# A change to a kernel

A Trainium2 kernel in Tile. Each change is traced through the code before it is run; then its result is given, and at the end why.

## The inputs

From the reference program:

~~~python
D_MODEL = 1024
BATCH = 1
SEQ = 1024
DEPTH = 2
GRID_W = 64
CTX_LEN = 256
N_MIXERS = 2
EPS = 1e-6
S5_GC = 16
S5_G = D_MODEL // S5_GC
S5_P = 64
MLA_H = 16
MLA_NOPE = 64
MLA_ROPE = 32
MLA_V = 64
MLA_QL = D_MODEL // 2
MLA_KVL = D_MODEL // 4
MLA_QK = MLA_NOPE + MLA_ROPE
ROPE_BASE = 10000.0
Q_BLOCK = 128
FFN_HIDDEN = ((8 * D_MODEL + 3 * 256 - 1) // (3 * 256)) * 256
kernel_name = 'hybrid_s5_mla_adaln_prefix_trunk'
_drawn_inputs = setup_inputs
def setup_inputs(seed: int = 0) -> dict:
    key = jax.random.key(seed)
    ks = iter(jax.random.split(key, 64))
    f32 = jnp.float32
    D = D_MODEL
    NA = (DEPTH + 1) // 2
    NB = DEPTH // 2
    def nrm(shape, scale):
        return jax.random.normal(next(ks), shape, f32) * scale
    n = jnp.arange(S5_P, dtype=f32)
    return {
        'x': nrm((BATCH, SEQ, D), 1.0),
        'c': nrm((BATCH, D), 1.0),
        'ctx': nrm((BATCH, CTX_LEN, D), 1.0),
        'c_ctx': nrm((D,), 1.0),
        'mod_w': nrm((DEPTH, D, 6 * D), 0.5 * D ** -0.5),
        'mod_b': nrm((DEPTH, 6 * D), 0.02),
        'norm_mix': 1.0 + nrm((DEPTH, D), 0.02),
        'norm_ffn': 1.0 + nrm((DEPTH, D), 0.02),
        'ffn_w_in': nrm((DEPTH, D, 2 * FFN_HIDDEN), D ** -0.5),
        'ffn_w_out': nrm((DEPTH, FFN_HIDDEN, D), FFN_HIDDEN ** -0.5),
        's5_w_in': nrm((NA, D, D), D ** -0.5),
        's5_A_re': -0.5 + nrm((NA, 2, S5_G, S5_P), 0.01),
        's5_A_im': math.pi * n + nrm((NA, 2, S5_G, S5_P), 0.01),
        's5_log_step': jax.random.uniform(next(ks), (NA, 2, S5_G), f32, math.log(1e-3), math.log(1e-1)),
        's5_B_re': nrm((NA, 2, S5_G, S5_P, S5_GC), (2 * S5_GC) ** -0.5),
        's5_B_im': nrm((NA, 2, S5_G, S5_P, S5_GC), (2 * S5_GC) ** -0.5),
        's5_C_re': nrm((NA, 2, S5_G, S5_GC, S5_P), S5_P ** -0.5),
        's5_C_im': nrm((NA, 2, S5_G, S5_GC, S5_P), S5_P ** -0.5),
        's5_D': nrm((NA, D), 1.0),
        's5_w_glu': nrm((NA, D, 2 * D), D ** -0.5),
        's5_w_out': nrm((NA, D, D), D ** -0.5),
        'mla_w_in': nrm((NB, D, MLA_QL + MLA_KVL + MLA_ROPE), D ** -0.5),
        'mla_q_a_norm': 1.0 + nrm((NB, MLA_QL), 0.02),
        'mla_kv_a_norm': 1.0 + nrm((NB, MLA_KVL), 0.02),
        'mla_w_q_b': nrm((NB, MLA_QL, MLA_H * MLA_QK), MLA_QL ** -0.5),
        'mla_w_kv_b': nrm((NB, MLA_KVL, MLA_H * (MLA_NOPE + MLA_V)), MLA_KVL ** -0.5),
        'mla_q_norm': 1.0 + nrm((NB, MLA_QK), 0.02),
        'mla_k_norm': 1.0 + nrm((NB, MLA_QK), 0.02),
        'mla_w_o': nrm((NB, MLA_H * MLA_V, D), (MLA_H * MLA_V) ** -0.5),
    }
def setup_inputs(seed=0):
    import zlib
    import numpy as np
    out = dict(_drawn_inputs(seed))
    spreads = {}
    factors = {'ctx': 7.948,
     'c_ctx': 3.31,
     'norm_mix': 8.0,
     'norm_ffn': 6.52,
     's5_A_re': 8.0,
     's5_A_im': 3.028,
     's5_log_step': 3.649,
     's5_B_re': 4.44,
     's5_B_im': 4.391,
     's5_C_re': 4.298,
     's5_C_im': 4.118,
     'mla_q_a_norm': 8.0,
     'mla_kv_a_norm': 8.0,
     'mla_w_q_b': 2.831,
     'mla_q_norm': 8.0,
     'mla_k_norm': 8.0}
    for name, (base, spread) in spreads.items():
        noise = np.random.default_rng([zlib.crc32(name.encode()), seed]).standard_normal(out[name].shape)
        drawn = base * np.exp(spread * noise) if base else spread * noise
        out[name] = __import__('jax').numpy.asarray(drawn.astype(out[name].dtype))
    for name, factor in factors.items():
        out[name] = (out[name] * factor).astype(out[name].dtype)
    return out
~~~

## The kernel

This version passes the check below. Parts that the changes do not touch are left out, as marked.

~~~python
import math
import numpy as np
import concourse.bass as bass
import concourse.tile as tile
from concourse import mybir
F32 = mybir.dt.float32
F32R = mybir.dt.float32r
I32 = mybir.dt.int32
AF = mybir.ActivationFunctionType
ALU = mybir.AluOpType
AX = mybir.AxisListType
PSUM = bass.MemoryType.PSUM
DRAM = bass.MemoryType.DRAM
D = 1024
SEQ = 1024
CTX = 256
TB = 8
JC = CTX // TB
JL = SEQ // TB
J = JC + JL
TOK = CTX + SEQ
HID = 2816
NH = HID // 128
G = 64
P = 64
C16 = 16
HEADS = 16
QK = 96
EPS = 1e-6
GRID_W = 64
ROPE = 32
ROPE_BASE = 10000.0
MAGIC = 12582912.0
TWO_PI_DOWN = 6.283185
# ... lines 35 to 38 left out
SCALE = QK ** -0.5
def _units(w):
    k, n = w.shape
    return np.ascontiguousarray(
        w.reshape(k // 128, 128, n // 128, 128).transpose(2, 1, 0, 3)).reshape(n // 128, 128, k)
def _swap_index():
    i = np.arange(ROPE).reshape(2, 2, ROPE // 4)
    return i[:, ::-1].reshape(-1)
def _rope_rows():
    half = ROPE // 2
    n = np.arange(SEQ)
    row = (n // GRID_W).astype(np.float32)
    col = (n % GRID_W).astype(np.float32)
    inv = np.float32(ROPE_BASE) ** (-np.arange(0, half, 2, dtype=np.float32) / np.float32(half))
    ang = np.stack([row[:, None] * inv, col[:, None] * inv], axis=1).astype(np.float32)
    cos, sin = np.cos(ang), np.sin(ang)
    c = np.stack([cos, cos], axis=2).reshape(SEQ, ROPE).T
    s = np.stack([-sin, sin], axis=2).reshape(SEQ, ROPE).T
    order = (8 * np.arange(JL)[None, :] + np.arange(TB)[:, None]).reshape(-1)
    return c[:, order].astype(np.float32), s[:, order].astype(np.float32)
def _constants():
    k = {}
    k["ident"] = np.eye(128, dtype=np.float32)
    idx = np.zeros((128, J), np.float32)
    j = np.arange(J)
    idx[:64] = j
    idx[64:] = np.where(j < JC, JC - 1 - j, J - 1 + JC - j)
    k["idx"] = idx
    dm = np.zeros((128, C16), np.float32)
    for p in range(128):
        if p % 32 < 16:
            dm[p, p % 32] = 1.0
    k["dmask"] = dm
    c, s = _rope_rows()
    one = np.ones((64, SEQ), np.float32)
    k["tq"] = np.stack([np.concatenate([one, c, s]), np.concatenate([c, s, one])], axis=1).reshape(128, 2 * SEQ)
    tk = np.concatenate([c, s, c, s])
    tc_ = np.concatenate([np.ones((ROPE, CTX)), np.zeros((ROPE, CTX))] * 2).astype(np.float32)
    k["tk"] = np.concatenate([tc_, tk], axis=1).astype(np.float32)
    r = np.arange(128)
    m = np.ones((128, 2 * 128), np.float32)
    m[:, 0:128] = ((r[:, None] < 64) & (r[:, None] % 32 == r[None, :] % 32))
    k["sel"] = m
    qs = np.zeros((128, 8), np.float32)
    qs[:96, 0] = 1.0
    qs[:32, 1] = 1.0
    qs[64:, 1] = 1.0
    qs[:64, 2] = 1.0
    qs[64:, 3] = 1.0
    qs[:32, 4] = 1.0
    k["rsel"] = qs
    return k
def _prepare(inp):
# ... lines 92 to 99 left out
    o["cT"] = cc.reshape(2, 8, 128).transpose(2, 1, 0).reshape(128, 16)
    mw = a["mod_w"]
    o["mw0"] = mw[0][:, :2048].reshape(8, 128, 4, 512).transpose(2, 1, 0, 3).reshape(4, 128, 4096)
    o["mt0"] = mw[0][:, 2048:].T.reshape(32, 128, D)
    o["mt1"] = mw[1].T.reshape(48, 128, D)
    o["modb"] = a["mod_b"].reshape(2, 48, 128).transpose(2, 0, 1).reshape(128, 96)
# ... lines 106 to 113 left out
    o["are"] = a["s5_A_re"][0].transpose(0, 2, 1).reshape(128, G)
    o["aim"] = a["s5_A_im"][0].transpose(0, 2, 1).reshape(128, G)
    o["ls"] = np.repeat(a["s5_log_step"][0][:, None, :], P, axis=1).reshape(128, G)
    o["bre"] = a["s5_B_re"][0].transpose(0, 2, 1, 3).reshape(128, G * C16)
    o["bim"] = a["s5_B_im"][0].transpose(0, 2, 1, 3).reshape(128, G * C16)
    o["cre"] = a["s5_C_re"][0].transpose(0, 3, 1, 2).reshape(128, G * C16)
    o["cim"] = a["s5_C_im"][0].transpose(0, 3, 1, 2).reshape(128, G * C16)
    dk = np.zeros((4, 32, 16), np.float32)
    dk[:, :16, :] = a["s5_D"][0].reshape(16, 4, 16).transpose(1, 2, 0)
    o["dk"] = dk.reshape(128, 16)
    w = a["mla_w_in"][0]
    sw = _swap_index()
# ... lines 126 to 149 left out
def trunk(tc, I, out, dbg=None):
    nc = tc.nc
    dbg = dbg or {}
    V, S, Q, T = nc.vector, nc.scalar, nc.gpsimd, nc.tensor
    dma = nc.sync.dma_start
    def mul(o, a, b, e=V):
        e.tensor_tensor(o, a, b, op=ALU.mult)
    def add(o, a, b, e=V):
        e.tensor_tensor(o, a, b, op=ALU.add)
    def sub(o, a, b, e=V):
        e.tensor_tensor(o, a, b, op=ALU.subtract)
    def ts(o, a, s1, s2, o0, o1, e=V):
        e.tensor_scalar(o, a, s1, s2, op0=o0, op1=o1)
    def copy(o, a):
        S.activation(o, a, AF.Copy)
    def split(h, l, x):
        S.activation(h, x, AF.Copy)
        V.tensor_tensor(l, x, h.bitcast(F32), op=ALU.subtract)
    opened = []
    def pool(name, bufs=1, side="left", space=None):
        kw = {} if space is None else {"space": space}
        cm = tc.tile_pool(name=name, bufs=bufs, side=side, reuse_waits="tile", **kw)
        p = cm.__enter__()
        opened.append((p, cm))
        return p
    def close(*ps):
        for p in ps:
            i = [k for k, (q, _) in enumerate(opened) if q is p][0]
            opened.pop(i)[1].__exit__(None, None, None)
    cp = pool("root")
    wp = pool("w", 3)
    dcm = tc.tile_pool(name="dr", bufs=1, space=DRAM)
    dp = dcm.__enter__()
    pp = None
    def psA():
        return pp.tile([128, 2, 512], F32, name="psA", tag="psA", bufs=2)
    def psB(n=4):
        return pp.tile([128, 512], F32, name="psB", tag="psB", bufs=n)
    def load_w(ap, n):
        raw = wp.tile([128, 1024], F32, name="wr", tag="wr")
        h = wp.tile([128, 1024], F32R, name="wh", tag="wh")
        l = wp.tile([128, 1024], F32R, name="wl", tag="wl")
        dma(raw[:, :n * 128], ap)
        split(h[:, :n * 128], l[:, :n * 128], raw[:, :n * 128])
        return h, l
    def mm3(outs, w, xs, nk):
        h, l = w
        for k in range(nk):
            wk = slice(k * 128, k * 128 + 128)
            for i, (ww, part) in enumerate(((l, 0), (h, 1), (h, 0))):
                for n, o in enumerate(outs):
                    T.matmul(o, ww[:, wk], xs(k, n)[part],
                             start=(k == 0 and i == 0), stop=(k == nk - 1 and i == 2))
    def const(name, w, p=cp):
        t = p.tile([128, w], F32, name=name)
        dma(t, I[name])
        return t
    ident = const("ident", 128)
    sel = const("sel", 256)
    ones = sel[:, 128:256]
    modb = const("modb", 96)
# ... lines 211 to 213 left out
    eps = cp.tile([128, 1], F32, name="eps")
    V.memset(eps, EPS)
    hpi = cp.tile([128, 1], F32, name="hpi")
    V.memset(hpi, math.pi / 2)
    magic = cp.tile([128, 1], F32, name="magic")
    V.memset(magic, MAGIC)
    modv = [cp.tile([128, 48, 2], F32, name=f"mod{l}") for l in range(2)]
    amul = cp.tile([128, 4, 8, 2], F32, name="amul")
    def mod_bias(l, i0, i1):
        add(modv[l][:, i0:i1, :], modv[l][:, i0:i1, :],
            modb[:, l * 48 + i0:l * 48 + i1, None].to_broadcast([128, i1 - i0, 2]))
    def mod_gain(l, half):
        i = (1 if half == 0 else 4) * 8
        n = 2 * l + half
        V.scalar_tensor_tensor(amul[:, n], modv[l][:, i:i + 8, :], 1.0,
                               gn[:, n * 8:n * 8 + 8, None].to_broadcast([128, 8, 2]),
                               op0=ALU.add, op1=ALU.mult)
    def mshift(l, half, ft, v):
        return modv[l][:, (0 if half == 0 else 24) + ft, v:v + 1]
    def mgate(l, half, ft, v):
        return modv[l][:, (16 if half == 0 else 40) + ft, v:v + 1]
    def rstd_of(p, sq_fns, dim, ncol, nsub, pst):
        acc = p.tile([128, ncol], F32, name="acc", tag="nacc", bufs=1)
        for i, f in enumerate(sq_fns):
            if i == 0:
                f(acc)
            else:
                sq = p.tile([128, ncol], F32, name="sq", tag="ns", bufs=3)
                f(sq)
                add(acc, acc, sq)
        pt = pst()
        w = ncol // nsub
        for n in range(nsub):
            T.matmul(pt[:, n, :w], ones, acc[:, n * w:n * w + w], start=True, stop=True)
        r = p.tile([128, ncol], F32, name="rst", tag="nr", bufs=1)
        S.activation(acc.rearrange("p (n w) -> p n w", n=nsub), pt[:, :nsub, :w], AF.Sqrt,
                     bias=eps, scale=1.0 / dim)
        V.reciprocal(r, acc)
        return r
    def modnorm(p, xs, ncol, nsub, ranges, l, half, outs, pst, shape=lambda t: t):
        def sqf(x):
            return lambda o: S.activation(shape(o), x, AF.Square)
        r = rstd_of(p, [sqf(x) for x in xs], D, ncol, nsub, pst)
        for ft in range(8):
            t = p.tile([128, ncol], F32, name="nt", tag="ns", bufs=3)
            mul(shape(t), xs[ft], shape(r))
            for view, v in ranges:
                ts(view(t), view(t), amul[:, 2 * l + half, ft, v:v + 1], mshift(l, half, ft, v),
                   ALU.mult, ALU.add)
            o = outs(ft)
            split(o[:, 0, :ncol], o[:, 1, :ncol], t)
    def mixed(t):
        return t.rearrange("p (t j) -> p t j", j=J)
    R0 = ((lambda t: mixed(t)[:, :, 0:JC], 1), (lambda t: mixed(t)[:, :, JC:J], 0))
    RL = ((lambda t: t, 0),)
    RC = ((lambda t: t, 1),)
    def hl_of(tiles, w):
        return lambda k, n: (tiles[k][:, 0, n * w:n * w + w], tiles[k][:, 1, n * w:n * w + w])
    ubd = [dp.tile([128, TOK], F32, name=f"ub{f}") for f in range(8)]
    ybd = [dp.tile([128, TOK], F32, name=f"yb{f}") for f in range(8)]
    ktd = [dp.tile([8, 32, 240], F32, name=f"kd{f}") for f in range(8)]
    xld = dp.tile([128, 8, SEQ], F32, name="xld")
    qd = dp.tile([HEADS, 2, 128, 2, 512], F32, name="qd")
    kd = dp.tile([HEADS, 128, 2, TOK], F32, name="kdr")
    vd = dp.tile([HEADS, 128, 10, 128], F32, name="vd")
    rkd = dp.tile([10, HEADS, 128], F32, name="rkd")
    rsd = dp.tile([HEADS, SEQ], F32, name="rsd")
    od = dp.tile([HEADS, 2, 128, 512], F32, name="od")
    pp = pool("ps0", 4, space=PSUM)
    sp = pool("s5p")
    r8 = sp.tile([128, G], F32, name="r8")
    f8 = sp.tile([128, G], F32, name="f8")
    bp = [sp.tile([128, TB, G], F32, name=n) for n in ("bpr", "bpi")]
    cpw = [sp.tile([128, TB, G], F32, name=n) for n in ("cpr", "cpi")]
    bbr = sp.tile([128, G + 1, C16], F32, name="bbr")
    bbi = sp.tile([128, G + 1, C16], F32, name="bbi")
    ccr = sp.tile([128, G, C16], F32, name="ccr")
    cni = sp.tile([128, G, C16], F32, name="cni")
    def frac(o, y, n):
        ts(n, y, MAGIC, MAGIC, ALU.add, ALU.subtract)
        sub(o, y, n)
    def trig(c, s, f, a, sign=1.0):
        S.activation(a, f, AF.Abs)
        S.activation(s, f, AF.Sin, scale=sign * TWO_PI_DOWN)
        S.activation(c, a, AF.Sin, scale=-TWO_PI_DOWN, bias=hpi)
    def mod_first(st):
        cT = st.tile([128, 8, 2], F32, name="cT")
        dma(cT.rearrange("p a b -> p (a b)"), I["cT"])
        S.activation(cT, cT, AF.Silu)
        m2 = st.tile([2, 2048], F32, name="m2")
        for n in range(4):
            pt = psB()
            for k in range(8):
                if k % 4 == 0:
                    mw = st.tile([128, 4, 512], F32, name="mw", bufs=3)
                    dma(mw.rearrange("p a b -> p (a b)"), I["mw0"][n][:, k * 512:k * 512 + 2048])
                T.matmul(pt[0:2, :], cT[:, k, :], mw[:, k % 4, :], start=k == 0, stop=k == 7)
            copy(m2[:, n * 512:n * 512 + 512], pt[0:2, :])
        pt = psB()
        for i in range(16):
            T.transpose(pt[:, 2 * i:2 * i + 2], m2[0:2, i * 128:i * 128 + 128], ident[0:2, 0:2])
        add(modv[0][:, 0:16, :], pt[:, :32].rearrange("p (a b) -> p a b", b=2),
            modb[:, 0:16, None].to_broadcast([128, 16, 2]))
        mod_gain(0, 0)
    def discretise(st):
        W = G
        def small(name, dt=F32):
            return st.tile([128, W], dt, name=name)
        are, aim, ls = small("are"), small("aim"), small("ls")
# ... lines 323 to 327 left out
        def tanh_exp(o, x):
            S.activation(t1, x, AF.Tanh, scale=0.5)
            ts(t2, t1, -1.0, 1.0, ALU.mult, ALU.add)
            V.reciprocal(t2, t2)
            ts(t1, t1, 1.0, 1.0, ALU.mult, ALU.add)
            mul(o, t1, t2)
# ... lines 334 to 353 left out
        pr = st.tile([128, 9, W], F32, name="pr")
        pi = st.tile([128, 9, W], F32, name="pi")
# ... lines 356 to 366 left out
        m1 = st.tile([128, 8, W], F32, name="m1")
        m3_ = st.tile([128, 8, W], F32, name="m3")
# ... lines 369 to 379 left out
        qr = st.tile([128, 8, W], F32, name="qr")
        qi = st.tile([128, 8, W], F32, name="qi")
# ... lines 382 to 389 left out
        for o, x in zip(bp, (qr, qi)):
            V.tensor_copy(o[0:64], x[0:64, ::-1, :])
            S.activation(o[64:128], x[64:128], AF.Copy)
        for o, x in zip(cpw, (pr, pi)):
            S.activation(o[0:64], x[0:64, 1:9], AF.Copy)
            V.tensor_copy(o[64:128], x[64:128, 8:0:-1, :])
        den, cr, ci, li = small("den"), small("cr"), small("ci"), aim
        mul(den, la, la)
        mul(t1, li, li)
# ... lines 399 to 411 left out
        gh = G // 2
        for g0 in (0, gh):
            bre = st.tile([128, gh, C16], F32, name="bre")
            bim = st.tile([128, gh, C16], F32, name="bim")
            tb = st.tile([128, gh, C16], F32, name="tb")
# ... lines 417 to 429 left out
        S.activation(cni, cni, AF.Copy, scale=-1.0)
    hp = pool("s5h", 8, "right")
    st = pool("st")
    def w_in_chunk(c, xc):
        h = []
        def outs(ft):
            o = hp.tile([128, 2, 640], F32R, name="h")
            h.append(o)
            return o
        modnorm(st, [xc[:, f] for f in range(8)], 640, 2, R0, 0, 0, outs, psA)
        return h
    def w_in_mm(c, h):
        for m in range(8):
            w = load_w(I["swi"][m], 8)
            pt = psA()
            mm3([pt[:, 0, :320], pt[:, 1, :320]], w, hl_of(h, 320), 8)
            ut = hp.tile([128, 640], F32, name="ut", bufs=2)
            copy(ut.rearrange("p (n w) -> p n w", n=2), pt[:, :, :320])
            dma(ubd[m][:, c * 640:c * 640 + 640], ut)
    def load_x(c):
        x = st.tile([128, 8, 640], F32, name="xc", bufs=1)
        for f in range(0, 8, 2):
            dma(x[:, f:f + 2], I["xT"][:, f:f + 2, c * 640:c * 640 + 640])
        return x
    x = load_x(0)
    mod_first(st)
    h = w_in_chunk(0, x)
    discretise(st)
    w_in_mm(0, h)
    h = w_in_chunk(1, load_x(1))
    w_in_mm(1, h)
    close(st, hp)
    idx = const("idx", J, sp)
    dmask = const("dmask", C16, sp)
    dk = const("dk", 16, sp)
    gp = pool("gr", 2)
    def stacks(g0):
        sh = [128, 4, TB, C16]
        def pw(t):
            return t.rearrange("p t g -> p g t")[:, g0:g0 + 4, :, None].to_broadcast(sh)
        def cf(t):
            return t[:, g0:g0 + 4, None, :].to_broadcast(sh)
        def one(name, p0, x0, p1, x1, sg, e, nb):
            a = gp.tile(sh, F32, name=name, tag=name, bufs=nb)
            u = gp.tile(sh, F32, name="su", tag="su" + ("v" if e is V else "q"), bufs=1)
            mul(a, pw(p0), cf(x0), e)
            mul(u, pw(p1), cf(x1), e)
            e.tensor_tensor(a, a, u, op=sg)
            return a
# ... lines 479 to 482 left out
        bt = []
        for x_, n in ((br_, "btr"), (bi_, "bti")):
# ... lines 485 to 487 left out
            b = gp.tile([128, 512], F32, name=n, tag=n, bufs=3)
            copy(b, pt)
            bt.append(b)
        crf = cr_.rearrange("p g t c -> p g (t c)")
        cmf = cm_.rearrange("p g t c -> p g (t c)")
        pt, pt2 = psB(), psB()
        pairs = ((bbr, crf, ccr), (bbi, cmf, cni))
        for s in range(4):
            g = g0 + s
            for lo, hi, oc, cc_ in ((0, 128, 112, None), (0, 64, 128, 0), (64, 128, 0, 16)):
                for i, (bb, cx, c0) in enumerate(pairs):
                    lh = bb[lo:hi, g:g + 2, :].rearrange("p a b -> p (a b)")
                    rh = c0[:, g, :] if cc_ is None else cx[lo:hi, s, cc_:cc_ + 112]
                    o = (pt2 if oc == 128 else pt)[32 * s:32 * s + 32]
                    T.matmul(o[:, oc:oc + (16 if cc_ is None else 112)], lh, rh,
                             start=i == 0, stop=i == 1, tile_position=(lo, 32 * s))
        kt = gp.tile([128, 240], F32, name="kt")
        copy(kt[:, 0:128], pt[:, 0:128])
        copy(kt[:, 128:240], pt2[:, 128:240])
        V.scalar_tensor_tensor(kt[:, 112:128], dmask, dk[:, g0 // 4:g0 // 4 + 1], kt[:, 112:128],
                               op0=ALU.mult, op1=ALU.add)
        dma(ktd[g0 // 8][g0 % 8:g0 % 8 + 4].rearrange("s c k -> (s c) k"), kt)
        return bt, crf, cmf
    def tables(g0):
        ty = gp.tile([128, 4, J], F32, name="ty", bufs=1)
        tn = gp.tile([128, 4, J], F32, name="tn", bufs=1)
        tcs = gp.tile([128, 4, J], F32, name="tcs")
        tsn = gp.tile([128, 4, J], F32, name="tsn")
        for i in range(4):
            S.activation(ty[:, i], idx, AF.Copy, scale=f8[:, g0 + i:g0 + i + 1])
        S.activation(tn, ty, AF.Identity, bias=magic)
        V.scalar_tensor_tensor(ty, tn, MAGIC, ty, op0=ALU.subtract, op1=ALU.subtract)
        trig(tcs, tsn, ty, tn, -1.0)
        return tcs, tsn
    sh4 = [128, 2, 2, J]
    def pair_a(g0, i0, stk, tab, ug):
        bt, crf, cmf = stk
        va = psA()
        for i in range(2):
            s = i0 + i
            for part in range(2):
                T.matmul(va[:, i, part * J:part * J + J], bt[part][:, s * 128:s * 128 + 128],
                         ug[:, (g0 + s) % 8], start=True, stop=True)
        vv = va[:, :, :2 * J].rearrange("p g (r j) -> p g r j", r=2)
        cb = tab[0][:, i0:i0 + 2]
        sb = tab[1][:, i0:i0 + 2]
        pc = gp.tile(sh4, F32, name="pc", bufs=2)
        pq = gp.tile(sh4, F32, name="pq", bufs=2)
        mul(pc, vv, cb[:, :, None, :].to_broadcast(sh4))
        mul(pq, vv, sb[:, :, None, :].to_broadcast(sh4))
        w = gp.tile([128, 2, 2, J + 1], F32, name="ww", bufs=3)
        add(w[:, 0, :, :J], pc[:, :, 0], pq[:, :, 1], Q)
        sub(w[:, 1, :, :J], pc[:, :, 1], pq[:, :, 0], Q)
        S.activation(w[64:128, :, :, J:J + 1], w[64:128, :, :, 0:1], AF.Copy)
        z = gp.tile(sh4, F32, name="zz", bufs=3)
        Q.memset(z[0:64, :, :, 0:1], 0.0)
        Q.memset(z[64:128, :, :, JC - 1:JC], 0.0)
        for part in range(2):
            for i in range(2):
                g = g0 + i0 + i
                def scan(o, x_, lo, n, init):
                    V.tensor_tensor_scan(o, r8[lo:lo + 64, g:g + 1].to_broadcast([64, n]), x_,
                                         init, op0=ALU.mult, op1=ALU.add)
                zf, zb = z[0:64, part, i], z[64:128, part, i]
                wf, wb = w[0:64, part, i], w[64:128, part, i]
                scan(zf[:, 1:J], wf[:, 0:J - 1], 0, J - 1, 0.0)
                scan(zb[:, 0:JC - 1][:, ::-1], wb[:, 1:JC][:, ::-1], 64, JC - 1, 0.0)
                scan(zb[:, JC:J][:, ::-1], wb[:, JC + 1:J + 1][:, ::-1], 64, JL, zb[:, 0:1])
        qc = gp.tile(sh4, F32, name="qc", bufs=2)
        qs = gp.tile(sh4, F32, name="qs", bufs=2)
        mul(qc, z, cb[:, None].to_broadcast(sh4))
        mul(qs, z, sb[:, None].to_broadcast(sh4))
        hs = gp.tile(sh4, F32, name="hs", bufs=3)
        sub(hs[:, 0], qc[:, 0], qs[:, 1], Q)
        add(hs[:, 1], qc[:, 1], qs[:, 0], Q)
        return hs
    def pair_b(g0, i0, stk, hs, ug, mt, gy):
        bt, crf, cmf = stk
        py = psB()
        for i in range(2):
            s = i0 + i
            gl = (g0 + s) % 8
            o = py[:, i * J:i * J + J]
            T.matmul(o, mt[:, gl], ug[:, gl], start=True, stop=False)
            T.matmul(o, crf[:, s], hs[:, 0, i], start=False, stop=False)
            T.matmul(o, cmf[:, s], hs[:, 1, i], start=False, stop=True)
        gl = (g0 + i0) % 8
        S.activation(gy[:, gl:gl + 2], py[:, :2 * J].rearrange("p (g j) -> p g j", g=2), AF.Gelu_apprx_tanh)
    for ft in range(8):
        ug = gp.tile([128, 8, J], F32, name="ug")
# ... lines 578 to 580 left out
        gy = gp.tile([128, 8, J], F32, name="gy")
        stk = [stacks(ft * 8), stacks(ft * 8 + 4)]
        mt = gp.tile([128, 8, 128], F32, name="mt")
# ... lines 584 to 594 left out
    xp = pool("x0")
    x = xp.tile([128, 8, TOK], F32, name="x")
    hl = pool("hl0", 17)
    s0 = pool("s0")
    sbc = s0.tile([128, 2, 1024], F32, name="sbc")
# ... lines 600 to 602 left out
    def mod_row(l, i, vecs=(0, 1)):
        w = wp.tile([128, 1024], F32, name="wr", tag="wr")
        dma(w, I["mt0"][i - 16] if l == 0 else I["mt1"][i])
        for v in vecs:
            scr = s0.tile([128, 1024], F32, name="scr", tag="scr", bufs=1)
            V.scalar_tensor_tensor(scr, w, 1.0, sbc[:, v, :], op0=ALU.mult, op1=ALU.mult,
                                   accum_out=modv[l][:, i, v:v + 1])
    def hlt():
        return hl.tile([128, 2, 640], F32R, name="hl", tag="hl")
    for f in range(8):
        dma(x[:, f], I["xT"][:, f])
    def resid0(m, pv, c0, half):
        for n in range(2):
            for v, js in ((1, slice(0, JC)), (0, slice(JC, J))):
                xv = mixed(x[:, m, c0 + n * 320:c0 + n * 320 + 320])[:, :, js]
                V.scalar_tensor_tensor(xv, mixed(pv[:, n])[:, :, js], mgate(0, half, m, v), xv,
                                       op0=ALU.mult, op1=ALU.add)
    def halves(t):
        return t.rearrange("p (n w) -> p n w", n=2)
    for c in range(2):
        c0 = c * 640
        gyt = []
        for ft in range(8):
            raw = s0.tile([128, 4, J], F32, name="gr", tag="gr", bufs=2)
# ... lines 627 to 633 left out
        for m in range(8):
# ... lines 635 to 640 left out
            sg = s0.tile([128, 2, 320], F32, name="sg", tag="sg", bufs=2)
# ... lines 642 to 659 left out
    if dbg.get("stop") == 2:
        dma(dbg["x"], x)
        return
    def ffn(p, hlt, l, h, nsub, w, resid_to, groups, pst, extra=lambda i: None):
        def hidden(i):
            pts = []
            for m in (i, NH + i):
                wt = load_w(I[f"fi{l}"][m], 8)
                pt = pst()
                mm3([pt[:, n, :w] for n in range(nsub)], wt, hl_of(h, w), 8)
                pts.append(pt[:, :nsub, :w])
            sg = p.tile([128, nsub, w], F32, name="sg", tag="sg", bufs=2)
            S.activation(sg, pts[0], AF.Silu)
            mul(sg, pts[1], sg)
            o = hlt()
            split(o[:, 0].rearrange("p (n w) -> p n w", n=nsub),
                  o[:, 1].rearrange("p (n w) -> p n w", n=nsub), sg)
            extra(i)
            return o
        def project(i0, tiles):
            n_ = len(tiles)
            for m in range(8):
                wt = load_w(I[f"fo{l}"][m][:, i0 * 128:(i0 + n_) * 128], n_)
                pt = pst()
                mm3([pt[:, n, :w] for n in range(nsub)], wt, hl_of(tiles, w), n_)
                resid_to(m, pt[:, :nsub, :w], i0 + n_ == NH)
        i0 = 0
        pend = None
        for gsz in groups:
            tiles = [hidden(i0)]
            if pend:
                project(*pend)
            for i in range(1, gsz):
                tiles.append(hidden(i0 + i))
            pend = (i0, tiles)
            i0 += gsz
        project(*pend)
    for c in range(2):
        h = []
        def houts(ft):
            o = hlt()
            h.append(o)
            return o
# ... lines 703 to 722 left out
    if dbg.get("stop") == 3:
        dma(dbg["x"], x)
        return
# ... lines 726 to 729 left out
    pp = pool("ps1", 8, space=PSUM)
    def psN():
        return psB(8).rearrange("p (n w) -> p n w", n=1)
    qa = pool("qa", 1, "right")
    scq = cp.tile([128, HEADS, 8], F32, name="scq")
    rsum = cp.tile([128, HEADS, 8], F32, name="rsum")
    qan = [qa.tile([128, 2, SEQ], F32R, name=f"qan{k}") for k in range(4)]
    ckn = qa.tile([128, 2, 2, TOK], F32R, name="ckn")
    krot = qa.tile([128, TOK], F32, name="krot")
    pess = qa.tile([128, 10], F32, name="pess")
# ... lines 740 to 742 left out
    for ci_, (c0, ncol) in enumerate(((0, 256), (256, 512), (768, 512))):
        nt = TB if ci_ == 0 else 4
        h = []
        def houts(ft):
            o = mp.tile([128, 2, 512], F32R, name="hm", tag="hm", bufs=9)
            h.append(o)
            return o
# ... lines 750 to 755 left out
        def proj(m):
            wt = load_w(I["wi"][m], 8)
            pt = psB(8)
            mm3([pt[:, :ncol]], wt, lambda k, n: (h[k][:, 0, :ncol], h[k][:, 1, :ncol]), 8)
            return pt[:, :ncol]
        def low_rank(ms, dim, g0, dst):
            raws = []
            for m in ms:
                pt = proj(m)
                t = mp.tile([128, 512], F32, name="lr", tag="lr", bufs=5)[:, :ncol]
                copy(t, pt)
                raws.append(t)
            r = rstd_of(mp, [(lambda o, t=t: S.activation(o, t, AF.Square)) for t in raws], dim, ncol, 1, psN)
            for i, t in enumerate(raws):
                V.scalar_tensor_tensor(t, t, gm[:, g0 + i:g0 + i + 1], r, op0=ALU.mult, op1=ALU.mult)
                split(*dst(i), t)
        low_rank((4, 5), 256, 8, lambda i: (ckn[:, i, 0, c0:c0 + ncol], ckn[:, i, 1, c0:c0 + ncol]))
        pt = proj(6)
        sq = mp.tile([128, 512], F32, name="sq", tag="ns", bufs=3)[:, :ncol]
        S.activation(sq, pt, AF.Square)
        pk = mp.tile([128, 512], F32, name="lr", tag="lr", bufs=5)[:, :ncol]
# ... lines 777 to 789 left out
    tq = mp.tile([128, 2, SEQ], F32, name="tq")
    dma(tq.rearrange("p a b -> p (a b)"), I["tq"])
    kss = mp.tile([128, 10, HEADS], F32, name="kss")
    kraw = []
    for hp_ in range(8):
        wt = load_w(I["wk"][hp_], 2)
        kr = mp.tile([128, TOK], F32, name=f"kraw{hp_}")
        kraw.append(kr)
        pss = psB(8)
        for c0, ncol in ((0, 512), (512, 512), (1024, 256)):
# ... lines 800 to 803 left out
            sq = mp.tile([128, 512], F32, name="sq", tag="sq", bufs=3)
# ... lines 805 to 810 left out
    S.activation(kss, kss, AF.Sqrt, bias=eps, scale=1.0 / QK)
    V.reciprocal(kss, kss)
    rt = mp.tile([128, 2, 128], F32, name="rt")
    ksf = kss.rearrange("p a b -> p (a b)")
    pt = psB(8)
# ... lines 816 to 821 left out
    def values_proj(hg):
        wt = load_w(I["wv"][hg], 4)
        vt = mp.tile([128, 10, 4, 128], F32R, name="vt", bufs=1)
# ... lines 825 to 837 left out
    def keys_out(hp_):
        rb = mp.tile([128, TOK], F32, name="rb", bufs=1)
        rw = mp.tile([128, TOK], F32, name="rw", bufs=1)
# ... lines 841 to 848 left out
        for lo, t in ((0, rb), (64, rw)):
            o = mp.tile([128, 2, TOK], F32R, name="ko", bufs=1)
# ... lines 851 to 854 left out
    def queries_out(hd):
# ... lines 856 to 858 left out
        for hf in range(2):
# ... lines 860 to 862 left out
            sq = mp.tile([128, 512], F32, name="sq", tag="sq", bufs=3)
            S.activation(sq, pt, AF.Square)
            qf = mp.tile([128, 512], F32, name="qf", bufs=2)
            V.scalar_tensor_tensor(qf, pt, gm[:, par:par + 1], tq[:, par, cs_], op0=ALU.mult, op1=ALU.mult)
            qt = mp.tile([128, 2, 512], F32R, name="qt", bufs=2)
# ... lines 868 to 879 left out
    S.activation(scq, scq, AF.Sqrt, bias=eps, scale=1.0 / QK)
# ... lines 881 to 884 left out
    pp = pool("ps2", 2, space=PSUM)
    at = pool("at")
    kv = {}
    def load_kv(hd):
        kt = at.tile([128, 2, TOK], F32R, name="kt", bufs=2)
        dma(kt.bitcast(F32), kd[hd])
        vt = at.tile([128, 10, 128], F32R, name="vt", bufs=2)
        dma(vt.bitcast(F32), vd[hd])
        kv[hd] = kt, vt
    def scores(hd, i, qt):
        kt = kv[hd][0]
        pa = pp.tile([128, 3, 512], F32, name="psS", tag="psS", bufs=2)
# ... lines 897 to 901 left out
        mx = at.tile([128, 2], F32, name="mx", bufs=4)
# ... lines 903 to 905 left out
        p = at.tile([128, TOK], F32, name="p", bufs=10)
        S.activation(p, flat, AF.Exp, bias=mx[:, 1:2], scale=sc, accum_out=rsum[:, hd, i:i + 1])
        return p
    def key_tile(u, k):
        hd, ps, _ = u
        tp = pp.tile([128, 512], F32, name="psT", tag="psT", bufs=1)
        for b in range(4):
            T.transpose(tp[:, b * 128:b * 128 + 128], ps[b][:, k * 128:k * 128 + 128], ident)
        pf = at.tile([128, 512], F32, name="pf", bufs=5)
        ph_ = at.tile([128, 512], F32R, name="ph", bufs=5)
        pl_ = at.tile([128, 512], F32R, name="pl", bufs=5)
        copy(pf, tp)
        V.tensor_copy(ph_, pf)
        sub(pl_, pf, ph_.bitcast(F32), Q)
        return ph_, pl_
    units = [(hd, hf) for hd in range(HEADS) for hf in range(2)]
    def new_unit(n):
        hd, hf = units[n]
        if hf == 0 and hd + 1 < HEADS:
            load_kv(hd + 1)
        qt = at.tile([128, 2, 512], F32R, name="qt", bufs=3)
        dma(qt.bitcast(F32), qd[hd, hf])
        return hd, [], qt
# ... lines 929 to 932 left out
    for n, (hd, hf) in enumerate(units):
        nxt = new_unit(n + 1) if n + 1 < len(units) else None
        po = pp.tile([128, 512], F32, name="psO", tag="psO", bufs=1)
        pend = []
        def pv(k, hl_):
            for part in range(2):
                T.matmul(po, kv[hd][1][:, k], hl_[part], start=k == 0 and part == 0, stop=k == 9 and part == 1)
# ... lines 940 to 948 left out
        ot = at.tile([128, 512], F32, name="ot", bufs=2)
# ... lines 950 to 954 left out
    pt = pp.tile([128, 512], F32, name="psT", tag="psT", bufs=1)
    T.transpose(pt[:, 0:128], rsf, ident)
    rt = at.tile([128, 128], F32, name="rt", bufs=1)
# ... lines 958 to 960 left out
    pp = pool("ps3", 8, space=PSUM)
    xp = pool("x1")
    hl = pool("hl1", 18)
    s1 = pool("s1")
    x = xp.tile([128, 8, SEQ], F32, name="xl")
    def hlt1():
        return hl.tile([128, 2, 512], F32R, name="hl", tag="hl")
    for f in range(8):
        dma(x[:, f], xld[:, f])
    for c in range(2):
        cs_ = slice(c * 512, c * 512 + 512)
        ot = []
        for f in range(8):
            oa = s1.tile([128, 512], F32, name="oa", bufs=2)
            ob = s1.tile([128, 512], F32, name="ob", bufs=2)
            rb = s1.tile([128, 512], F32, name="rb", bufs=2)
# ... lines 977 to 992 left out
    if dbg.get("stop") == 4:
        dma(dbg["x"], x)
        return
    for c in range(2):
        cs_ = slice(c * 512, c * 512 + 512)
        h = []
        def houts1(ft):
            o = hlt1()
            h.append(o)
            return o
        modnorm(s1, [x[:, f, cs_] for f in range(8)], 512, 1, RL, 1, 1, houts1, psN)
        def resid1(m, pv_, last, cs_=cs_):
            V.scalar_tensor_tensor(x[:, m, cs_], pv_[:, 0], mgate(1, 1, m, 0), x[:, m, cs_],
                                   op0=ALU.mult, op1=ALU.add)
            if last:
                dma(out[:, m, cs_], x[:, m, cs_])
        ffn(s1, hlt1, 1, h, 1, 512, resid1, (6, 6, 5, 5), psN)
    close(s1, hl, xp, pp, wp, cp)
    dcm.__exit__(None, None, None)
def kernel(**inputs):
    import concourse.bacc as _bacc
    import concourse.tile as _tile
    from concourse.bass_utils import run_bass_kernel_spmd as _run
    arrays = {f"in_{n}": v for n, v in _prepare(inputs).items()}
    nc = _bacc.Bacc("TRN2", target_bir_lowering=False, num_devices=1)
    I = {n[3:]: nc.dram_tensor(n, v.shape, mybir.dt.from_np(v.dtype), kind="ExternalInput").ap()
         for n, v in arrays.items()}
    out = nc.dram_tensor("out", (128, 8, SEQ), F32, kind="ExternalOutput").ap()
    with _tile.TileContext(nc) as tc:
        trunk(tc, I, out)
    r = _run(nc, [arrays], core_ids=[0])
    o = np.asarray(r.results[0]["out"])
    return np.ascontiguousarray(
        o.transpose(2, 1, 0).reshape(TB, JL, D).transpose(1, 0, 2).reshape(1, SEQ, D))
~~~

## The check

Each version is built for the chip and then run in the instruction-level simulator with its race detector on. The run must end, and the outputs must be finite and agree with the reference within bounds. A version can fail by a data race, a semaphore race, a deadlock, NaN or inf, wrong values, a read of memory that it has not written, or a refusal by the build. The simulator fills memory that was never written with NaN and refuses most reads of bytes that still belong to an earlier tile. Tile gives a tile its slot at its first write; tiles of one tag take their slots in the order in which the code first writes them, while other ready work may be reordered; a deadlock over slots is found when the kernel is built.

## Change 1, to the kernel above

~~~diff
--- before.py
+++ after.py
@@ -59,11 +59,9 @@
 def _constants():
     k = {}
     k["ident"] = np.eye(128, dtype=np.float32)
-    idx = np.zeros((128, J), np.float32)
     j = np.arange(J)
-    idx[:64] = j
-    idx[64:] = np.where(j < JC, JC - 1 - j, J - 1 + JC - j)
-    k["idx"] = idx
+    steps = np.stack([j, np.where(j < JC, JC - 1 - j, J - 1 + JC - j)]).astype(np.float32)
+    k["idx"] = np.broadcast_to(steps.reshape(1, 2 * J), (128, 2 * J))
     dm = np.zeros((128, C16), np.float32)
     for p in range(128):
         if p % 32 < 16:
@@ -99,7 +97,7 @@
     o["cc"] = cc
     o["cT"] = cc.reshape(2, 8, 128).transpose(2, 1, 0).reshape(128, 16)
     mw = a["mod_w"]
-    o["mw0"] = mw[0][:, :2048].reshape(8, 128, 4, 512).transpose(2, 1, 0, 3).reshape(4, 128, 4096)
+    o["mw0"] = mw[0][:, :2048].reshape(8, 128, 2048)
     o["mt0"] = mw[0][:, 2048:].T.reshape(32, 128, D)
     o["mt1"] = mw[1].T.reshape(48, 128, D)
     o["modb"] = a["mod_b"].reshape(2, 48, 128).transpose(2, 0, 1).reshape(128, 96)
@@ -111,15 +109,18 @@
     o["swi"] = _units(a["s5_w_in"][0])
     o["swg"] = _units(a["s5_w_glu"][0])
     o["swo"] = _units(a["s5_w_out"][0])
-    o["are"] = a["s5_A_re"][0].transpose(0, 2, 1).reshape(128, G)
-    o["aim"] = a["s5_A_im"][0].transpose(0, 2, 1).reshape(128, G)
-    o["ls"] = np.repeat(a["s5_log_step"][0][:, None, :], P, axis=1).reshape(128, G)
-    o["bre"] = a["s5_B_re"][0].transpose(0, 2, 1, 3).reshape(128, G * C16)
-    o["bim"] = a["s5_B_im"][0].transpose(0, 2, 1, 3).reshape(128, G * C16)
-    o["cre"] = a["s5_C_re"][0].transpose(0, 3, 1, 2).reshape(128, G * C16)
-    o["cim"] = a["s5_C_im"][0].transpose(0, 3, 1, 2).reshape(128, G * C16)
-    dk = np.zeros((4, 32, 16), np.float32)
-    dk[:, :16, :] = a["s5_D"][0].reshape(16, 4, 16).transpose(1, 2, 0)
+    def states(v, perm):
+        v = v.reshape((2, G // 2, 2) + v.shape[2:]).transpose(perm)
+        return v.reshape(128, -1)
+    o["are"] = states(a["s5_A_re"][0], (2, 3, 1, 0))
+    o["aim"] = states(a["s5_A_im"][0], (2, 3, 1, 0))
+    o["ls"] = states(np.repeat(a["s5_log_step"][0][:, :, None], P, axis=2), (2, 3, 1, 0))
+    o["bre"] = states(a["s5_B_re"][0], (2, 3, 1, 0, 4))
+    o["bim"] = states(a["s5_B_im"][0], (2, 3, 1, 0, 4))
+    o["cre"] = states(a["s5_C_re"][0], (2, 4, 1, 0, 3))
+    o["cim"] = states(a["s5_C_im"][0], (2, 4, 1, 0, 3))
+    dk = np.zeros((2, 2, 32, 16), np.float32)
+    dk[:, :, :16, :] = a["s5_D"][0].reshape(16, 2, 2, 16).transpose(2, 1, 3, 0)
     o["dk"] = dk.reshape(128, 16)
     w = a["mla_w_in"][0]
     sw = _swap_index()
@@ -176,6 +177,10 @@
         for p in ps:
             i = [k for k, (q, _) in enumerate(opened) if q is p][0]
             opened.pop(i)[1].__exit__(None, None, None)
+    def finish():
+        for p in [q for q, _ in reversed(opened)]:
+            close(p)
+        dcm.__exit__(None, None, None)
     cp = pool("root")
     wp = pool("w", 3)
     dcm = tc.tile_pool(name="dr", bufs=1, space=DRAM)
@@ -300,18 +305,20 @@
         cT = st.tile([128, 8, 2], F32, name="cT")
         dma(cT.rearrange("p a b -> p (a b)"), I["cT"])
         S.activation(cT, cT, AF.Silu)
-        m2 = st.tile([2, 2048], F32, name="m2")
+        m2 = st.tile([128, 512], F32, name="m2")
+        pts = [psB() for _ in range(4)]
+        for k in range(8):
+            mw = st.tile([128, 2048], F32, name="mw", bufs=2)
+            dma(mw, I["mw0"][k])
+            for n in range(4):
+                T.matmul(pts[n][32 * n:32 * n + 2, :], cT[:, k, :], mw[:, n * 512:n * 512 + 512],
+                         start=k == 0, stop=k == 7, tile_position=(0, 32 * n))
         for n in range(4):
-            pt = psB()
-            for k in range(8):
-                if k % 4 == 0:
-                    mw = st.tile([128, 4, 512], F32, name="mw", bufs=3)
-                    dma(mw.rearrange("p a b -> p (a b)"), I["mw0"][n][:, k * 512:k * 512 + 2048])
-                T.matmul(pt[0:2, :], cT[:, k, :], mw[:, k % 4, :], start=k == 0, stop=k == 7)
-            copy(m2[:, n * 512:n * 512 + 512], pt[0:2, :])
+            copy(m2[32 * n:32 * n + 2], pts[n][32 * n:32 * n + 2, :])
         pt = psB()
         for i in range(16):
-            T.transpose(pt[:, 2 * i:2 * i + 2], m2[0:2, i * 128:i * 128 + 128], ident[0:2, 0:2])
+            r = slice(32 * (i // 4), 32 * (i // 4) + 2)
+            T.transpose(pt[:, 2 * i:2 * i + 2], m2[r, (i % 4) * 128:(i % 4) * 128 + 128], ident[r, r])
         add(modv[0][:, 0:16, :], pt[:, :32].rearrange("p (a b) -> p a b", b=2),
             modb[:, 0:16, None].to_broadcast([128, 16, 2]))
         mod_gain(0, 0)
@@ -387,12 +394,14 @@
         mul(m1, pi[:, 0:8], c8b)
         mul(m3_, pr[:, 0:8], s8b)
         sub(qi, m1, m3_)
+        def by_d(t, d):
+            return t.rearrange("p t (r d) -> p t r d", d=2)[:, :, :, d]
         for o, x in zip(bp, (qr, qi)):
-            V.tensor_copy(o[0:64], x[0:64, ::-1, :])
-            S.activation(o[64:128], x[64:128], AF.Copy)
+            V.tensor_copy(by_d(o, 0), by_d(x, 0)[:, ::-1])
+            copy(by_d(o, 1), by_d(x, 1))
         for o, x in zip(cpw, (pr, pi)):
-            S.activation(o[0:64], x[0:64, 1:9], AF.Copy)
-            V.tensor_copy(o[64:128], x[64:128, 8:0:-1, :])
+            copy(by_d(o, 0), by_d(x, 0)[:, 1:9])
+            V.tensor_copy(by_d(o, 1), by_d(x, 1)[:, 8:0:-1])
         den, cr, ci, li = small("den"), small("cr"), small("ci"), aim
         mul(den, la, la)
         mul(t1, li, li)
@@ -409,8 +418,8 @@
         mul(ci, ci, den)
         Q.memset(bbr[:, G], 0.0)
         Q.memset(bbi[:, G], 0.0)
-        gh = G // 2
-        for g0 in (0, gh):
+        gh = G // 4
+        for g0 in range(0, G, gh):
             bre = st.tile([128, gh, C16], F32, name="bre")
             bim = st.tile([128, gh, C16], F32, name="bim")
             tb = st.tile([128, gh, C16], F32, name="tb")
@@ -430,13 +439,19 @@
         S.activation(cni, cni, AF.Copy, scale=-1.0)
     hp = pool("s5h", 8, "right")
     st = pool("st")
-    def w_in_chunk(c, xc):
+    def w_in_stats(xc):
+        r = rstd_of(st, [(lambda o, f=f: S.activation(o, xc[:, f], AF.Square)) for f in range(8)], D, 640, 2, psA)
+        for f in range(8):
+            mul(xc[:, f], xc[:, f], r, (V, Q)[f % 2])
+    def w_in_apply(xc):
         h = []
-        def outs(ft):
+        for f in range(8):
+            t = xc[:, f]
+            for view, v in R0:
+                ts(view(t), view(t), amul[:, 0, f, v:v + 1], mshift(0, 0, f, v), ALU.mult, ALU.add)
             o = hp.tile([128, 2, 640], F32R, name="h")
+            split(o[:, 0], o[:, 1], t)
             h.append(o)
-            return o
-        modnorm(st, [xc[:, f] for f in range(8)], 640, 2, R0, 0, 0, outs, psA)
         return h
     def w_in_mm(c, h):
         for m in range(8):
@@ -447,19 +462,22 @@
             copy(ut.rearrange("p (n w) -> p n w", n=2), pt[:, :, :320])
             dma(ubd[m][:, c * 640:c * 640 + 640], ut)
     def load_x(c):
-        x = st.tile([128, 8, 640], F32, name="xc", bufs=1)
+        x = st.tile([128, 8, 640], F32, name="xc", bufs=2)
         for f in range(0, 8, 2):
             dma(x[:, f:f + 2], I["xT"][:, f:f + 2, c * 640:c * 640 + 640])
         return x
     x = load_x(0)
+    w_in_stats(x)
     mod_first(st)
-    h = w_in_chunk(0, x)
+    h = w_in_apply(x)
     discretise(st)
+    x = load_x(1)
+    w_in_stats(x)
     w_in_mm(0, h)
-    h = w_in_chunk(1, load_x(1))
+    h = w_in_apply(x)
     w_in_mm(1, h)
     close(st, hp)
-    idx = const("idx", J, sp)
+    idx = const("idx", 2 * J, sp)
     dmask = const("dmask", C16, sp)
     dk = const("dk", 16, sp)
     gp = pool("gr", 2)
@@ -492,18 +510,25 @@
         cmf = cm_.rearrange("p g t c -> p g (t c)")
         pt, pt2 = psB(), psB()
         pairs = ((bbr, crf, ccr), (bbi, cmf, cni))
-        for s in range(4):
-            g = g0 + s
-            for lo, hi, oc, cc_ in ((0, 128, 112, None), (0, 64, 128, 0), (64, 128, 0, 16)):
-                for i, (bb, cx, c0) in enumerate(pairs):
-                    lh = bb[lo:hi, g:g + 2, :].rearrange("p a b -> p (a b)")
-                    rh = c0[:, g, :] if cc_ is None else cx[lo:hi, s, cc_:cc_ + 112]
-                    o = (pt2 if oc == 128 else pt)[32 * s:32 * s + 32]
-                    T.matmul(o[:, oc:oc + (16 if cc_ is None else 112)], lh, rh,
-                             start=i == 0, stop=i == 1, tile_position=(lo, 32 * s))
+        for gi in range(2):
+            rows = slice(64 * gi, 64 * gi + 64)
+            for prl in range(2):
+                slot = 32 * (2 * gi + prl)
+                o = (pt, pt2)[gi][slot:slot + 32]
+                pos = (64 * gi, slot)
+                for d, oc, c0 in ((0, 128, 0), (1, 0, 16)):
+                    q = 2 * prl + d
+                    for i, (bb, cx, _) in enumerate(pairs):
+                        T.matmul(o[:, oc:oc + 112], bb[rows, g0 + q:g0 + q + 2, :].rearrange("p a b -> p (a b)"),
+                                 cx[rows, q, c0:c0 + 112], start=i == 0, stop=i == 1, tile_position=pos)
+                for i in range(4):
+                    q = 2 * prl + i // 2
+                    bb, _, c0 = pairs[i % 2]
+                    T.matmul(o[:, 112:128], bb[rows, g0 + q:g0 + q + 2, :].rearrange("p a b -> p (a b)"),
+                             c0[rows, g0 + q, :], start=i == 0, stop=i == 3, tile_position=pos)
         kt = gp.tile([128, 240], F32, name="kt")
-        copy(kt[:, 0:128], pt[:, 0:128])
-        copy(kt[:, 128:240], pt2[:, 128:240])
+        copy(kt[0:64], pt[0:64, :240])
+        copy(kt[64:128], pt2[64:128, :240])
         V.scalar_tensor_tensor(kt[:, 112:128], dmask, dk[:, g0 // 4:g0 // 4 + 1], kt[:, 112:128],
                                op0=ALU.mult, op1=ALU.add)
         dma(ktd[g0 // 8][g0 % 8:g0 % 8 + 4].rearrange("s c k -> (s c) k"), kt)
@@ -514,7 +539,7 @@
         tcs = gp.tile([128, 4, J], F32, name="tcs")
         tsn = gp.tile([128, 4, J], F32, name="tsn")
         for i in range(4):
-            S.activation(ty[:, i], idx, AF.Copy, scale=f8[:, g0 + i:g0 + i + 1])
+            S.activation(ty[:, i], idx[:, (i % 2) * J:(i % 2) * J + J], AF.Copy, scale=f8[:, g0 + i:g0 + i + 1])
         S.activation(tn, ty, AF.Identity, bias=magic)
         V.scalar_tensor_tensor(ty, tn, MAGIC, ty, op0=ALU.subtract, op1=ALU.subtract)
         trig(tcs, tsn, ty, tn, -1.0)
@@ -523,11 +548,12 @@
     def pair_a(g0, i0, stk, tab, ug):
         bt, crf, cmf = stk
         va = psA()
-        for i in range(2):
-            s = i0 + i
+        for d in range(2):
             for part in range(2):
-                T.matmul(va[:, i, part * J:part * J + J], bt[part][:, s * 128:s * 128 + 128],
-                         ug[:, (g0 + s) % 8], start=True, stop=True)
+                for gi in range(2):
+                    c0 = (i0 + d) * 128 + 64 * gi
+                    T.matmul(va[64 * gi:64 * gi + 64, d, part * J:part * J + J], bt[part][:, c0:c0 + 64],
+                             ug[:, (g0 + i0 + gi) % 8], start=True, stop=True, tile_position=(0, 64 * gi))
         vv = va[:, :, :2 * J].rearrange("p g (r j) -> p g r j", r=2)
         cb = tab[0][:, i0:i0 + 2]
         sb = tab[1][:, i0:i0 + 2]
@@ -538,21 +564,18 @@
         w = gp.tile([128, 2, 2, J + 1], F32, name="ww", bufs=3)
         add(w[:, 0, :, :J], pc[:, :, 0], pq[:, :, 1], Q)
         sub(w[:, 1, :, :J], pc[:, :, 1], pq[:, :, 0], Q)
-        S.activation(w[64:128, :, :, J:J + 1], w[64:128, :, :, 0:1], AF.Copy)
+        copy(w[:, :, 1, J:J + 1], w[:, :, 1, 0:1])
         z = gp.tile(sh4, F32, name="zz", bufs=3)
-        Q.memset(z[0:64, :, :, 0:1], 0.0)
-        Q.memset(z[64:128, :, :, JC - 1:JC], 0.0)
+        Q.memset(z[:, :, 0, 0:1], 0.0)
+        Q.memset(z[:, :, 1, JC - 1:JC], 0.0)
         for part in range(2):
-            for i in range(2):
-                g = g0 + i0 + i
-                def scan(o, x_, lo, n, init):
-                    V.tensor_tensor_scan(o, r8[lo:lo + 64, g:g + 1].to_broadcast([64, n]), x_,
-                                         init, op0=ALU.mult, op1=ALU.add)
-                zf, zb = z[0:64, part, i], z[64:128, part, i]
-                wf, wb = w[0:64, part, i], w[64:128, part, i]
-                scan(zf[:, 1:J], wf[:, 0:J - 1], 0, J - 1, 0.0)
-                scan(zb[:, 0:JC - 1][:, ::-1], wb[:, 1:JC][:, ::-1], 64, JC - 1, 0.0)
-                scan(zb[:, JC:J][:, ::-1], wb[:, JC + 1:J + 1][:, ::-1], 64, JL, zb[:, 0:1])
+            def scan(o, x_, d, n, init):
+                V.tensor_tensor_scan(o, r8[:, g0 + i0 + d:g0 + i0 + d + 1].to_broadcast([128, n]), x_,
+                                     init, op0=ALU.mult, op1=ALU.add)
+            zf, zb, wf, wb = z[:, part, 0], z[:, part, 1], w[:, part, 0], w[:, part, 1]
+            scan(zf[:, 1:J], wf[:, 0:J - 1], 0, J - 1, 0.0)
+            scan(zb[:, 0:JC - 1][:, ::-1], wb[:, 1:JC][:, ::-1], 1, JC - 1, 0.0)
+            scan(zb[:, JC:J][:, ::-1], wb[:, JC + 1:J + 1][:, ::-1], 1, JL, zb[:, 0:1])
         qc = gp.tile(sh4, F32, name="qc", bufs=2)
         qs = gp.tile(sh4, F32, name="qs", bufs=2)
         mul(qc, z, cb[:, None].to_broadcast(sh4))
@@ -563,16 +586,16 @@
         return hs
     def pair_b(g0, i0, stk, hs, ug, mt, gy):
         bt, crf, cmf = stk
-        py = psB()
-        for i in range(2):
-            s = i0 + i
-            gl = (g0 + s) % 8
-            o = py[:, i * J:i * J + J]
-            T.matmul(o, mt[:, gl], ug[:, gl], start=True, stop=False)
-            T.matmul(o, crf[:, s], hs[:, 0, i], start=False, stop=False)
-            T.matmul(o, cmf[:, s], hs[:, 1, i], start=False, stop=True)
-        gl = (g0 + i0) % 8
-        S.activation(gy[:, gl:gl + 2], py[:, :2 * J].rearrange("p (g j) -> p g j", g=2), AF.Gelu_apprx_tanh)
+        for gi in range(2):
+            rows = slice(64 * gi, 64 * gi + 64)
+            gl = (g0 + i0 + gi) % 8
+            o = psB()[:, :J]
+            T.matmul(o, mt[:, (g0 % 8) + 2 * gi + i0 // 2], ug[:, gl], start=True, stop=False)
+            for i in range(4):
+                d, cx = i // 2, (crf, cmf)[i % 2]
+                T.matmul(o, cx[rows, i0 + d], hs[rows, i % 2, d], start=False, stop=i == 3,
+                         tile_position=(64 * gi, 0))
+            S.activation(gy[:, gl], o, AF.Gelu_apprx_tanh)
     for ft in range(8):
         ug = gp.tile([128, 8, J], F32, name="ug")
         src = ubd[ft].rearrange("(g c) (t j) -> t c g j", g=8, t=TB)
@@ -659,7 +682,7 @@
             resid0(m, pt[:, :, :320], c0, 0)
     if dbg.get("stop") == 2:
         dma(dbg["x"], x)
-        return
+        return finish()
     def ffn(p, hlt, l, h, nsub, w, resid_to, groups, pst, extra=lambda i: None):
         def hidden(i):
             pts = []
@@ -722,7 +745,7 @@
     close(s0, hl)
     if dbg.get("stop") == 3:
         dma(dbg["x"], x)
-        return
+        return finish()
     for f in range(8):
         dma(xld[:, f].rearrange("p (t j) -> p t j", t=TB),
             x[:, f].rearrange("p (t j) -> p t j", t=TB)[:, :, JC:J])
@@ -992,7 +1015,7 @@
                                    op0=ALU.mult, op1=ALU.add)
     if dbg.get("stop") == 4:
         dma(dbg["x"], x)
-        return
+        return finish()
     for c in range(2):
         cs_ = slice(c * 512, c * 512 + 512)
         h = []
@@ -1007,8 +1030,7 @@
             if last:
                 dma(out[:, m, cs_], x[:, m, cs_])
         ffn(s1, hlt1, 1, h, 1, 512, resid1, (6, 6, 5, 5), psN)
-    close(s1, hl, xp, pp, wp, cp)
-    dcm.__exit__(None, None, None)
+    finish()
 def kernel(**inputs):
     import concourse.bacc as _bacc
     import concourse.tile as _tile
~~~

### Trace

1. The hunks in order.
- `idx`: [128, J] becomes [128, 2J], a forward row then a backward row, on all partitions.
- `mw0`: reshaped to [8, 128, 2048].
- `states`: partitions become (gi, p) and columns (r, d); `dk` is reordered.
- `finish`: closes the open pools, then `dcm`.
- `mod_first`: four psB tiles held at once, `m2` [128, 512], `mw` [128, 2048] bufs 2, transposes from partitions 0/32/64/96 into one `pt`.
- `by_d`: direction moves to the free axis; `gh` becomes 16.
- `w_in_stats`, `w_in_apply`: normalisation in place on `xc`, now bufs 2; new call order.
- `stacks`: groups by `gi` into `pt`, `pt2`; `kt` copies by halves.
- `tables`, `pair_a`, `pair_b`: new indices, column tiles into `va`, one psB per `gi`.
- The returns call `finish`.

2. Host layout. The group is g = 2r + gi, the column is 2r + d, the partition is 64·gi + p. For A the axes (d, r, gi, p) under (2,3,1,0) give (gi, p, r, d). For C the axes (d, r, gi, c, p) under (2,4,1,0,3) give (gi, p, r, d, c), matching B. For `dk`, the group is 4·blk + 2·prl + gi; `transpose(2, 1, 3, 0)` gives (gi, prl, c, blk), partition 64·gi + 32·prl + c, which equals `slot + c`. `k["idx"]` is a broadcast view; whether it is made contiguous lies in left-out lines of `_prepare`.

3. psB slots in `mod_first`. All of `pts[0..3]` are first written at k = 0, filling the 4 slots. The fifth tile `pt` needs the slot of `pts[0]`, freed by the ScalarE copy, which depends only on the k = 7 matmul. No cycle. `mw` rotates 2 slots over k = 0..7, each read by four matmuls. Output starts 0, 32, 64, 96 match `tile_position=(0, 32 * n)`. The copies write `m2` rows 0:2, 32:34, 64:66, 96:98, and the transposes read exactly those rows. Block i holds columns 512·(i//4) + 128·(i%4) = 128·i, as before.

4. The transposes. `T.transpose(pt[:, 2 * i:2 * i + 2], m2[r, ...], ident[r, r])`:
- i = 0..3: operands at partition 0, columns 0:8.
- i = 4: operands at partition 32, columns 8:10.
- i = 8: partition 64, columns 16:18.
- i = 12..15: partition 96, columns 24:32.
Every output covers all 128 partitions of the single bank of `pt`. The Trainium skill, TensorE: Matmul & The Clock Gate, states that a transpose is a matmul and that the tile row follows the start partition of the operands. With 2 contraction rows these are four different row tiles. Is anything between i = 3 and i = 4? They are neighbours on TensorE with disjoint columns, so no data dependency joins them. Tile gives two TensorE instructions queue order only, and that does not cover row tiles. i = 4 needs the copy of `pts[1]`, but that wait is on ScalarE, not on the completion of i = 3. The Trainium skill, PSUM — Partial Sum Buffer, says different row tiles may not access one bank at the same time, software must order them, and such writes collide on the chip (silently wrong at 1 to 2 columns). The old code took every transpose from partition 0. The new code has unordered writes to one bank × quadrant at i = 3/4, 7/8 and 11/12: a PSUM bank conflict. No `tile_position` is passed here; whether it is derived from partition 96 is not printed.

5. SBUF in the `st` phase, per partition. `xc` grows from 20480 to 40960 bytes. `mw` falls from 3 × 8192 to 2 × 8192. `m2` falls from 8192 to 2048. `bre`, `bim`, `tb` fall from 3 × 2048 to 3 × 1024. Net for the `st` pool: 20480 − 8192 − 6144 − 3072 = +3072 bytes. The total cannot be formed from the printed lines.

6. Slots in the new order. `xc` holds both chunks in its 2 slots. `h` has 8 slots: chunk 1's first `split` waits for `w_in_mm(0, h)`, whose own `load_w` splits come earlier in the code and need nothing from chunk 1. `rst` (bufs 1) is released after the eight in-place `mul`. `amul[:, 0]` and `modv[0][:, 0:8]` are written in `mod_first`, before `w_in_apply`. The GpSimd `mul` has SBUF operands only. No deadlock arises.

7. `stacks` accumulation. For gi = 0, prl = 0, slot 0: group one writes columns 128:240, group two 0:112, group three 112:128, each opened with `start` after the earlier one ended; a start clears bits, not data. Slots are 0, 32 in `pt` (row tile 0) and 64, 96 in `pt2` (row tile 64), so each bank sees one row tile. The copies read `pt[0:64, :240]` and `pt2[64:128, :240]`, all written. The last read `g0 + q + 2` = 60 + 3 + 2 = 65 = G + 1 is in bounds, and `bbr[:, G]` is memset. The diagonal sums d = 0, 1 over both pairs, as the old 128-row matmul did.

8. `mt` index. `ktd` entry g0%8 + s has s = 2·gi + prl; `pair_b` reads `(g0 % 8) + 2 * gi + i0 // 2`, the same. With g0 = 4, i0 = 2, gi = 1 it reads entry 7 for `gl` = 7; with i0 = 0, gi = 1 entry 6 for `gl` = 5, group 2·2 + 1 = 5. Consistent. The load of `mt` and the building of `bt` are left out.

9. `pair_a`. Column tiles 0 and 64 write disjoint partitions of bank d, columns up to 320, all single-matmul groups; column tiles may share a bank. `ug` index g0 + i0 + gi is the group 2r + gi. `cb`, `r8` and `idx` use column parity d. `z` forward gets column 0 and 1:160; backward gets 31, 0:31, 32:160. `w[:, :, 1, J]` is written before the third scan reads it; the forward one is never read. Scan inputs all start at partition 0.

10. `pair_b`. Each `gi` has its own psB. The group is one 128-row matmul followed by four 64-row matmuls at one row position, accumulating on the same elements. The four share a row tile; the first spans the whole array, and the same TensorE page says matmuls start and end in program order. For a change of tile size inside one bank the Trainium skill does not say more, so this stays a lesser risk.

11. `finish` closes the root pools `wp`, `cp` among the rest in reverse order and then `dcm`, the same end order as before.

12. Weighing. The values trace through consistently and no slot cycle is found. The one fault shown by the printed lines is step 4, and it comes early, in `mod_first`: four row tiles write one PSUM bank with nothing ordering them. A refusal by the build over the same transposes or over space is possible but rests on unseen lines. The forecast is a PSUM bank conflict.

Verdict before the run: it fails with a data race (chance of passing: 25 in 100).

### Result

The version failed with a data race.

~~~text
PsumBankConflict: PSUM bank conflict (core 0): PE WRITE(psB_239) and the earlier PE WRITE(psB_239) both use PSUM bank 4, partitions 0-31, and nothing orders them: the earlier instruction is PE instruction #38 and engine PE is only synchronized with PE instructions through #32. PSUM collision: two Tensor Engine matmuls from different row tiles (stationary operands at SBUF partitions 0 and 32, tiling mode 32x128) write the same PSUM bank quadrant (partitions 0-127 and 0-127) without ordering. The PE array runs different row tiles of one tiling mode concurrently; on trn2 this is NRT error 1004 (PSUM_COLLISION) at 4 or more fp32 columns per matmul and silently wrong sums at 1-2 columns.
Prior Instruction I-243 :  PE Matmult out=[dt.float32@psB_239_set+6:[[512, 128], [1, 2]]] in=[dt.float32@ident_63_set:[[128, 2], [1, 2]], dt.float32@m2_182_set+384:[[512, 2], [1, 128]]] start_tensor_calc=True stop_tensor_calc=True is_transpose=True tile_size=(32, 128) tile_position=(0, 0) 
Current Instruction I-244 :  PE Matmult wait:S[Activation_49]>=26 out=[dt.float32@psB_239_set+8:[[512, 128], [1, 2]]] in=[dt.float32@ident_63_set+4128:[[128, 2], [1, 2]], dt.float32@m2_182_set+16384:[[512, 2], [1, 128]]] start_tensor_calc=True stop_tensor_calc=True is_transpose=True tile_size=(32, 128) tile_position=(32, 0) 
~~~

## Trying a fix

Step 4 found this fault. The message's psB_239 is the fifth tile `pt` of `mod_first`; I-243 is the transpose i = 3 at row 0, writing from column 6, and I-244 is i = 4 at row 32, writing from column 8.

~~~diff
--- before.py
+++ after.py
@@ -316,10 +316,11 @@
         for n in range(4):
             copy(m2[32 * n:32 * n + 2], pts[n][32 * n:32 * n + 2, :])
-        pt = psB()
-        for i in range(16):
-            r = slice(32 * (i // 4), 32 * (i // 4) + 2)
-            T.transpose(pt[:, 2 * i:2 * i + 2], m2[r, (i % 4) * 128:(i % 4) * 128 + 128], ident[r, r])
-        add(modv[0][:, 0:16, :], pt[:, :32].rearrange("p (a b) -> p a b", b=2),
-            modb[:, 0:16, None].to_broadcast([128, 16, 2]))
+        for n in range(4):
+            pt = psB()
+            r = slice(32 * n, 32 * n + 2)
+            for i in range(4):
+                T.transpose(pt[:, 2 * i:2 * i + 2], m2[r, i * 128:i * 128 + 128], ident[r, r])
+            add(modv[0][:, 4 * n:4 * n + 4, :], pt[:, :8].rearrange("p (a b) -> p a b", b=2),
+                modb[:, 4 * n:4 * n + 4, None].to_broadcast([128, 4, 2]))
         mod_gain(0, 0)
     def discretise(st):
~~~

Each row tile now writes its own psB bank, so no bank receives two row tiles without a reader between them. The four new tiles reuse the four slots that the copies of `pts` free, so PSUM does not grow and no slot cycle appears. Four adds cover the same 16 columns. What remains is a later fault hidden by this early stop, perhaps in `pair_b`, where 128-row and 64-row matmuls share a bank, or in left-out lines. Chance of passing: 77 in 100.

The patched version passed the check.

The pass confirms that a separate psB tile per row tile closes the reported pair, and that the simulator finds no later fault in `pair_b` or elsewhere; the patched version was not run on a chip. The patch cures the fault. It keeps the column tiles of the change and gives up only the single `pt` and single `add`: there are now four of each.

## Why change 1 failed

The rule that decides the case is in the message and on the PSUM page that step 4 names: different row tiles may not access one bank at the same time, and software must order them. These writes are 2 columns wide, so on a chip the sums can come out wrong with no error. Before the change, all sixteen transposes read `m2[0:2, ...]`, one row tile.

The trace in hindsight. The forecast was right, and step 4 decided it.

The failing run settles that the build accepted the transposes and the space, and, for the rows 0 and 32 that the message prints, that the tile position follows the operands. The patched version changes only `mod_first`, so the `pair_b` doubt of step 10 passes the simulator; on a chip it is not run. The pairs 7/8 and 11/12 were not reported. Step 2 (`k["idx"]`), step 5 (space total) and step 8 (`mt`, `bt`) rested on left-out lines; the pass agrees with them.

To carry over. When a change moves matmul or transpose operands to different start partitions (0, 32, 64, 96), check whether TensorE writes from different row tiles of one tiling mode, with only queue order between them, land in one PSUM bank and quadrant; disjoint columns and queue order do not protect them.
